# A change to a kernel

A Trainium2 kernel in Tile. Each change is traced through the code before it is run; then its result is given, and at the end why.

## The inputs

From the reference program:

~~~python
D_MODEL = 1024
BATCH = 1
SEQ = 2048
DEPTH = 1
CHUNK = 64
MIX_WIDTH = D_MODEL
RET_WIDTH = MIX_WIDTH // 2
RWKV_WIDTH = MIX_WIDTH - RET_WIDTH
RET_HEADS = 4
RET_HEAD_DIM = RET_WIDTH // RET_HEADS
RWKV_HEAD_DIM = 64
RWKV_HEADS = RWKV_WIDTH // RWKV_HEAD_DIM
DECAY_LORA = 64
AAA_LORA = 64
GATE_LORA = 128
RWKV_COLS = 3 * RWKV_WIDTH + DECAY_LORA + AAA_LORA + GATE_LORA
IN_COLS = 4 * RET_WIDTH + RWKV_COLS
N_GROUPS = 4
EXPERTS_PER_GROUP = 8
N_EXPERTS = N_GROUPS * EXPERTS_PER_GROUP
TOP_K = 2
D_EXPERT = 512
MOE_BLOCK = 128
ROPE_BASE = 10000.0
NORM_EPS = 1e-6
RET_GN_EPS = 1e-5
RWKV_GN_EPS = 64e-5
kernel_name = 'hymba_retnet_rwkv7_hiermoe_block'
_drawn_inputs = setup_inputs
def setup_inputs(seed: int = 0) -> dict:
    key = jax.random.key(seed)
    ks = jax.random.split(key, 24)
    L, D = DEPTH, D_MODEL
    nrm = lambda k, shape, s: jax.random.normal(k, shape, jnp.float32) * s
    return {
        'x': nrm(ks[0], (BATCH, SEQ, D), 1.0),
        'norm1_gain': 1.0 + nrm(ks[1], (L, D), 0.02),
        'w_in': nrm(ks[2], (L, D, IN_COLS), D ** -0.5),
        'ret_gn_gain': 1.0 + nrm(ks[3], (L, RET_WIDTH), 0.02),
        'rwkv_mu': jax.random.uniform(ks[4], (L, RWKV_COLS), jnp.float32),
        'rwkv_w0': nrm(ks[5], (L, RWKV_WIDTH), 0.5) + 0.5,
        'rwkv_w_up': nrm(ks[6], (L, DECAY_LORA, RWKV_WIDTH), 0.5 * DECAY_LORA ** -0.5),
        'rwkv_a0': nrm(ks[7], (L, RWKV_WIDTH), 0.5),
        'rwkv_a_up': nrm(ks[8], (L, AAA_LORA, RWKV_WIDTH), 0.5 * AAA_LORA ** -0.5),
        'rwkv_g_up': nrm(ks[9], (L, GATE_LORA, RWKV_WIDTH), GATE_LORA ** -0.5),
        'rwkv_k_k': 0.85 + nrm(ks[10], (L, RWKV_WIDTH), 0.05),
        'rwkv_k_a': 1.0 + nrm(ks[11], (L, RWKV_WIDTH), 0.05),
        'rwkv_r_k': nrm(ks[12], (L, RWKV_HEADS, RWKV_HEAD_DIM), 0.1),
        'rwkv_gn_gain': 1.0 + nrm(ks[13], (L, RWKV_WIDTH), 0.02),
        'w_out': nrm(ks[14], (L, MIX_WIDTH, D), MIX_WIDTH ** -0.5),
        'norm2_gain': 1.0 + nrm(ks[15], (L, D), 0.02),
        'w_route_group': nrm(ks[16], (L, D, N_GROUPS), D ** -0.5),
        'b_route_group': nrm(ks[17], (L, N_GROUPS), 0.01),
        'w_route_expert': nrm(ks[18], (L, D, N_EXPERTS), D ** -0.5),
        'b_route_expert': nrm(ks[19], (L, N_EXPERTS), 0.01),
        'w_gate': nrm(ks[20], (L, N_EXPERTS, D, D_EXPERT), D ** -0.5),
        'w_up': nrm(ks[21], (L, N_EXPERTS, D, D_EXPERT), D ** -0.5),
        'w_down': nrm(ks[22], (L, N_EXPERTS, D_EXPERT, D), D_EXPERT ** -0.5),
        'final_norm_gain': 1.0 + nrm(ks[23], (D,), 0.02),
    }
def setup_inputs(seed=0):
    import zlib
    import numpy as np
    out = dict(_drawn_inputs(seed))
    spreads = {}
    factors = {'ret_gn_gain': 13.111,
     'rwkv_k_k': 24.046,
     'rwkv_gn_gain': 14.589,
     'b_route_group': 24.42,
     'b_route_expert': 14.198,
     'final_norm_gain': 8.472,
     'norm2_gain': 4.261}
    for name, (base, spread) in spreads.items():
        noise = np.random.default_rng([zlib.crc32(name.encode()), seed]).standard_normal(out[name].shape)
        drawn = base * np.exp(spread * noise) if base else spread * noise
        out[name] = __import__('jax').numpy.asarray(drawn.astype(out[name].dtype))
    for name, factor in factors.items():
        out[name] = (out[name] * factor).astype(out[name].dtype)
    return out
~~~

## The kernel

This version passes the check below. Parts that the changes do not touch are left out, as marked.

~~~python
import math
from contextlib import ExitStack
import numpy as np
import concourse.bass as bass
import concourse.tile as tile
from concourse import mybir
F32 = mybir.dt.float32
F32R = mybir.dt.float32r
BF16 = mybir.dt.bfloat16
I32 = mybir.dt.int32
AF = mybir.ActivationFunctionType
ALU = mybir.AluOpType
AX = mybir.AxisListType
PSUM = bass.MemoryType.PSUM
DRAM = bass.MemoryType.DRAM
S = 2048
TS = 2176
D = 1024
G = 512
NG = S // G
SG = 256
C0 = math.exp(-0.5)
ADL, ADB = (0, 1), 0
PRI, PRW, PRF, PRC, PRO = 2000, 10000, 6000, 10000, 0
PB = (2,) * 6 + (1,) * 4
XPL = (1, 3, 5)
NAH = 0
NFS = 6
FB = (2, 2, 2, 2, 2, 2, 2, 1, 1)
NRAW, NSP = 8, ((4, 0, 0), (4, 0, 0), (4, 0, 0))
SPLITS = ("av ap av vp", "av ap av av", "av ap av vp")
PRP, PRQ, PRN, PRA, PRM, PRT = 2000, 7000, 8, 6, 0, 0
RSC = 128.0 ** -0.5
PC = {"mu": (0, 14), "w0": (14, 4), "a0": (18, 4), "k_k": (22, 4), "k_a": (26, 4), "r_k": (30, 4),
      "gn": (34, 4), "rgn": (38, 4)}
CC = {}
def _const_blob():
    p = np.arange(128)
    parts = []
    def add(name, a):
        a = np.asarray(a, np.float32).reshape(128, -1)
        off = sum(x.shape[1] for x in parts)
        CC[name] = (off, a.shape[1])
        parts.append(a)
    same = (p[:, None] // 64 == p[None, :] // 64).astype(np.float32)
    add("ident", np.eye(128))
    add("blk2", 2.0 * same)
    add("sel2", 2.0 * (np.arange(8)[None, None, :] == 2 * np.arange(4)[None, :, None] + (p // 64)[:, None, None]))
    s, t = p[:, None] % 64, p[None, :] % 64
    add("maskp", np.where(p[None, :] < 64, s < t, s <= t))
    g = 1.0 - np.exp2(-5.0 - np.arange(4, dtype=np.float64))
    lg = np.log(g)
    m, n = p[:, None], p[None, :]
    add("scanm", np.broadcast_to((np.arange(128) % 64 != 0).astype(np.float32)[None], (128, 128)))
    cst = np.ascontiguousarray(np.concatenate(parts, 1))
    parts.clear()
    dm = []
    for h in range(4):
        e = np.exp(lg[h] * np.abs(n - m))
        dm.append(np.where((m // 64) <= (n // 64), e, 0.0) * RSC)
    add("dmask", np.concatenate(dm, 1))
    add("qdec", np.stack([np.exp(lg[h] * (p + 1.0)) * RSC for h in range(4)], 1))
    add("kdec", np.stack([np.exp(lg[h] * (127.0 - p)) for h in range(4)], 1))
    return cst, np.ascontiguousarray(np.concatenate(parts, 1)), [float(x) for x in np.exp(lg * 128.0)]
CST, CSG, G128 = _const_blob()
def _xident():
    xi = np.zeros((4, 32, 8, 32), np.float32)
    for q in range(4):
        for r in range(8):
            xi[q, :, r, 4 * r + q] = 1.0
    return xi.reshape(128, 8, 32)
def _const_blob2():
    p = np.arange(128)
    off, parts = {}, []
    def add(name, a):
        a = np.asarray(a, np.float32)
        off[name] = (sum(x.shape[1] for x in parts), a.shape[1])
        parts.append(a)
    add("ident", np.eye(128))
    add("tris", (p[:, None] < p[None, :]))
    add("ones", np.ones((128, 128)))
    add("tokv", np.arange(16)[None, :] * 128 + p[:, None])
    row = lambda a: np.broadcast_to(np.asarray(a, np.float32)[None], (128, len(a)))
    add("i4", row(np.arange(4)))
    add("i8", row(np.arange(8)))
    add("eoff", row(np.arange(32) * float(TS)))
    return np.ascontiguousarray(np.concatenate(parts, 1)), off
CST2, C2 = _const_blob2()
SPARE = np.tile((S + np.arange(TS) % 128).astype(np.float32).reshape(16, -1), (8, 1))
def _rope_tables():
    half = 64
    inv = np.float32(10000.0) ** (-(np.arange(half, dtype=np.float32)) / np.float32(half))
    inv = (10000.0 ** (-np.arange(half, dtype=np.float64) / half)).astype(np.float32)
    ang = (np.arange(S, dtype=np.float32)[None, :] * inv[:, None]).astype(np.float32)
    c, s = np.cos(ang.astype(np.float64)), np.sin(ang.astype(np.float64))
    return (np.concatenate([c, c], 0).astype(np.float32), np.concatenate([s, -s], 0).astype(np.float32))
def build(tc, A, out, dbg=None, phases=3):
    nc = tc.nc
    V, SC, GP, PE, SY = nc.vector, nc.scalar, nc.gpsimd, nc.tensor, nc.sync
    es = ExitStack()
    dram = es.enter_context(tc.tile_pool(name="dram", bufs=1, space=DRAM))
    pf_d = dram.tile([14, 128, S], F32, name="pf_d")
    mx_d = dram.tile([8, 128, S], F32, name="mx_d")
    h_d = dram.tile([S + 128, D], F32, name="h_d")
    xt_d = dram.tile([S, D], F32, name="xt_d")
    tab_d = dram.tile([32 * TS, 1], F32, name="tab_d")
    tw_d = dram.tile([32 * TS, 1], F32, name="tw_d")
    nl_d = dram.tile([16, 32, 32, 32], F32, name="nl_d")
    xl_d = dram.tile([16, 32, 32, 32], F32, name="xl_d")
    def mk(lab):
        if dbg is not None:
            dbg.setdefault("marks", []).append((lab, int(nc.get_next_instruction_name()[2:])))
    def mm(o, l, r, start=True, stop=True):
        PE.matmul(o, l, r, start=start, stop=stop)
    def rsqrt(pool, v, n, tag):
        y = pool.tile([128, n], F32, name=f"rs_y{n}", tag=f"rsy{n}")
        t = pool.tile([128, n], F32, name=f"rs_t{n}", tag=f"rst{n}")
        hx = pool.tile([128, n], F32, name=f"rs_h{n}", tag=f"rsh{n}")
        V.tensor_scalar(y.bitcast(I32), v.bitcast(I32), 1, None, op0=ALU.arith_shift_right)
        V.tensor_scalar(y.bitcast(I32), y.bitcast(I32), -1.0, float(0x5F3759DF), op0=ALU.mult, op1=ALU.add)
        V.tensor_scalar(hx, v, -0.5, None, op0=ALU.mult)
        for _ in range(3):
            V.tensor_tensor(t, y, y, op=ALU.mult)
            V.tensor_tensor(t, t, hx, op=ALU.mult)
            V.scalar_tensor_tensor(y, t, 1.5, y, op0=ALU.add, op1=ALU.mult)
        return y
    def split_w(hl, raw):
        SC.copy(hl[:, 0], raw)
        V.tensor_tensor(hl[:, 1], raw, hl[:, 0].bitcast(F32), op=ALU.subtract)
    def split_ps(ps, dst_h, dst_l):
        SC.copy(dst_h, ps)
        V.tensor_tensor(dst_l, ps, dst_h.bitcast(F32), op=ALU.subtract)
    rw, ga = ExitStack(), ExitStack()
    def opener(stack, side):
        return lambda n, b, **kw: stack.enter_context(tc.tile_pool(name=n, bufs=b, side=side, reuse_waits="tile", **kw))
    lp, gp = opener(rw, "left"), opener(ga, "right")
    tr, rp, sm, cp = lp("tr", 8), lp("rp", 1), lp("sm", 2), lp("cp", 1)
    pb, pr, py, pz = lp("pb", 2, space=PSUM), lp("pr", 1, space=PSUM), lp("py", 1, space=PSUM), lp("pz", 1, space=PSUM)
    gc, xp, ntp = gp("gc", 1), gp("xp", 1), gp("ntp", 1)
    wh, wr, ev, rk, rc = gp("wh", 3), gp("wr", 4), gp("ev", 3), gp("rk", 2), gp("rc", 4)
    pj, pkb = gp("pj", 2, space=PSUM), gp("pk", 1, space=PSUM)
    if True:
        cst = cp.tile([128, CST.shape[1]], F32, name="cst")
        SY.dma_start(cst, A["cst"])
        csg = gc.tile([128, CSG.shape[1]], F32, name="csg")
        SY.dma_start(csg, A["csg"])
        def cc(n, t=cst):
            o, w = CC[n]
            return t[:, o:o + w]
        ident, blk2, sel2, maskp = cc("ident"), cc("blk2"), cc("sel2"), cc("maskp")
        scanm, dmask, qdec, kdec = cc("scanm"), cc("dmask", csg), cc("qdec", csg), cc("kdec", csg)
        pcol = cp.tile([128, 42], F32, name="pcol")
        SY.dma_start(pcol, A["pcol"])
        def pcl(n, i):
            o, _ = PC[n]
            return pcol[:, o + i:o + i + 1]
        def pcr(n):
            o, w = PC[n]
            return pcol[:, o:o + w]
        pd = cp.tile([128, 14 + 4 * 4], F32, name="pd")
# ... lines 161 to 166 left out
        hrg = cp.tile([128, 4], F32, name="hrg")
        V.tensor_scalar(hrg, pcr("rgn"), 0.5, None, op0=ALU.mult)
        hrk = cp.tile([128, 4], F32, name="hrk")
        V.tensor_scalar(hrk, pcr("r_k"), 0.5, None, op0=ALU.mult)
        lw = cp.tile([128, 2, 512], F32, name="lw")
# ... lines 172 to 174 left out
        g1c = cp.tile([128, 8], F32, name="g1c")
        SY.dma_start(g1c, A["g1c"])
        prevc = cp.tile([128, 14], F32, name="prevc")
        V.memset(prevc, 0.0)
        epsn = cp.tile([128, 1], F32, name="epsn")
        V.memset(epsn, 1e-6)
        sbd = cp.tile([128, 4, 128], F32, name="sbd")
        V.memset(sbd, 0.0)
        srt = gc.tile([128, 4, 128], F32, name="srt")
        V.memset(srt, 0.0)
        inv_ = [cp.tile([128, 4, 2, 128], F32, name=f"inv{i}") for i in range(2)]
        for b_ in inv_:
            GP.memset(b_, 0.0)
        mbd = cp.tile([128, 4, 128], F32, name="mbd")
        GP.memset(mbd, 0.0)
        wbd = cp.tile([128, 4, 128], F32, name="wbd")
        GP.memset(wbd, 0.0)
        def soon():
            return tc.high_priority(offset=PRI)
        def wchunk(src):
            raw = wr.tile([128, 512], F32, name="wraw")
            SY.dma_start(raw, src)
            hl = wh.tile([128, 2, 512], F32R, name="whl")
            with soon():
                SC.copy(hl[:, 0], raw)
                V.tensor_tensor(hl[:, 1], raw, hl[:, 0].bitcast(F32), op=ALU.subtract)
            return hl
        def gemm_fm(i, nT):
            ps = pj.tile([128, 512], F32, name="pj")
            for kh in range(2):
                hl = wchunk(A["win"][i, :, kh * 512:(kh + 1) * 512])
                for k in range(4):
                    wa, wb = (hl[:, z, k * 128:(k + 1) * 128] for z in range(2))
                    n = nT[kh * 4 + k]
                    mm(ps, wa, n[:, 0], kh + k == 0, False)
                    mm(ps, wa, n[:, 1], False, False)
                    mm(ps, wb, n[:, 0], False, kh == 1 and k == 3)
            return ps
        def gemm_v(i, nT):
            ps = [pj.tile([128, 2, 256], F32, name="pj") for _ in range(2)]
# ... lines 215 to 226 left out
        XN = {}
        def norm_a(g):
            ss = sm.tile([128, 4, 2], F32, name="ss1")
            for tt in range(4):
                r0 = g * G + tt * 128
                if g == 0:
                    xr = ntp.tile([128, 2, 512], F32, name=f"nT{tt}")
                    SY.dma_start(xr.rearrange("p z c -> p (z c)"), A["x"][r0:r0 + 128, :])
                for hf in range(2):
                    if g == 0:
                        xt = xr[:, hf]
                    else:
                        xt = ev.tile([128, 512], F32, name="ev")
# ... lines 240 to 242 left out
            for k in range(8):
                xs.append(xp.tile([128, 512], F32, name=f"x{k}"))
                SY.dma_start(xs[k], A["xt"][k * 128:(k + 1) * 128, g * G:(g + 1) * G])
            v = sm.tile([128, 4], F32, name="v1")
# ... lines 247 to 249 left out
        def norm_b(g):
            (xs, rs), nT = XN.pop(g), []
            ps = pj.tile([128, 512], F32, name="pj")
            for tt in range(4):
                mm(ps[:, tt * 128:(tt + 1) * 128], rs[:, tt:tt + 1].to_broadcast([128, 128]), ident, tt == 0, tt == 3)
            rsb = ev.tile([128, 512], F32, name="ev")
            with soon():
                SC.copy(rsb, ps)
            for k in range(8):
                n = ntp.tile([128, 2, 512], F32R, name=f"nT{k}")
# ... lines 260 to 266 left out
        def rwkv_proj(g, nT):
            for ti in (12, 13, 4, 5, 6, 7, 0, 1, 2, 3, 8, 9, 10, 11):
                ps = gemm_fm(12 + ti, nT)
                fo = ev.tile([128, 512], F32, name="ev")
# ... lines 271 to 282 left out
        def head_center(y, nh, hd, eps, sq):
            y3 = y.rearrange("p (h d) -> p h d", h=nh)
            s1 = sm.tile([128, nh], F32, name=f"hs{nh}", tag=f"hs{nh}")
            V.tensor_reduce(s1, y3, axis=AX.X, op=ALU.add)
            V.tensor_scalar(s1, s1, -1.0 / hd, None, op0=ALU.mult)
            GP.tensor_tensor(y3, y3, s1[:, :, None].to_broadcast([128, nh, hd]), op=ALU.add)
            SC.activation(sq, y, AF.Square)
            v1 = sm.tile([128, nh], F32, name=f"hv{nh}", tag=f"hv{nh}")
            V.tensor_reduce(v1, sq.rearrange("p (h d) -> p h d", h=nh), axis=AX.X, op=ALU.add)
            V.tensor_scalar(v1, v1, 1.0 / hd, eps, op0=ALU.mult, op1=ALU.add)
            rs = rsqrt(sm, v1, nh, "hn")
            GP.tensor_tensor(y3, y3, rs[:, :, None].to_broadcast([128, nh, hd]), op=ALU.mult)
        ST, FN = {}, {}
        def rwkv_prep(u):
            t0 = u * 128
            mk(f'prep{u}')
            ar = rp.tile([128, 4, 2, 128], F32, name="ar", bufs=2)
            pt = rp.tile([128, 4, 2, 2, 128], F32, name="pt", bufs=2)
            bkt = rp.tile([128, 2, 512], F32, name="bkt", bufs=2)
            uv = rp.tile([128, 2, 512], F32, name="uv", bufs=2)
            bon = rp.tile([128, 4, 128], F32, name="bon", bufs=3)
            wc = rp.tile([128, 4, 2], F32, name="wc", bufs=2)
            def tmp(tag="tr", **kw):
                return tr.tile([128, 512], F32, name=tag, tag=tag, **kw)
            f3 = lambda x: x.rearrange("p (f t) -> p f t", f=4)
            c8 = lambda x: x.rearrange("p (c t) -> p c t", t=64)
            lo = tr.tile([128, 128], F32, name="lo", bufs=1)
            lg = tr.tile([128, 128], F32, name="lg", bufs=3)
            kt, rt, vt = tmp(), tmp(), tmp()
            SY.dma_start(lo, pf_d[12, :, t0:t0 + 128])
            SY.dma_start(lg, pf_d[13, :, t0:t0 + 128])
            for dst, b in ((kt, 4), (rt, 0), (vt, 8)):
                SY.dma_start(f3(dst), pf_d[b:b + 4, :, t0:t0 + 128].rearrange("f p t -> p f t"))
            psw = pb.tile([128, 4, 128], F32, name="pb")
            for i in range(4):
                mm(psw[:, i], lw[0:64, 0, i * 128:(i + 1) * 128], lo[0:64], i == 0, i == 3)
            psa = pb.tile([128, 4, 128], F32, name="pb")
            for i in range(4):
                mm(psa[:, i], lw[64:128, 0, i * 128:(i + 1) * 128], lo[64:128], i == 0, i == 3)
            sg_, ta, kkr, kk2 = tmp(), tmp(), tmp(), tmp()
            for i in range(4):
                SC.activation(f3(sg_)[:, i], psw[:, i], AF.Tanh, bias=hw0[:, i:i + 1], scale=0.5)
# ... lines 325 to 327 left out
            GP.tensor_scalar(sg_, sg_, 0.5, 0.5, op0=ALU.mult, op1=ALU.add)
            iw, wt = tmp(), sg_
            for i in range(4):
                V.tensor_tensor_scan(f3(iw)[:, i], scanm, f3(sg_)[:, i], 0.0, op0=ALU.mult, op1=ALU.add)
            SC.activation(wt, iw, AF.Exp, scale=-C0)
            SC.activation(iw, iw, AF.Exp, scale=C0)
            pss = pb.tile([128, 8], F32, name="pb")
            for i in range(4):
                mm(pss, f3(kk2)[:, i], sel2[:, i * 8:(i + 1) * 8], i == 0, i == 3)
            inv8 = sm.tile([128, 8], F32, name="inv8")
# ... lines 338 to 340 left out
            psi = pb.tile([128, 4, 128], F32, name="pb")
# ... lines 342 to 349 left out
            bk = tr.tile([128, 8, 128], F32, name="bk", bufs=1)
# ... lines 351 to 363 left out
            psb = pb.tile([128, 4, 128], F32, name="pb")
            mm(psb.rearrange("p f t -> p (f t)"), blk2, rt)
            V.tensor_tensor(bon, psb, f3(vt), op=ALU.mult)
            psv = pb.tile([128, 512], F32, name="pb")
# ... lines 368 to 376 left out
            for i in range(0, 4, 2):
                for h in range(2):
                    hs = slice(h * 64, h * 64 + 64)
                    psp = pb.tile([128, 4, 128], F32, name="pb")
# ... lines 381 to 386 left out
                pst = pb.tile([128, 2, 2, 128], F32, name="pb")
# ... lines 388 to 396 left out
            ln = rp.tile([128, 32, 32], F32, name="ln")
            xl = rp.tile([128, 8, 32], F32, name="xl")
            tm = rp.tile([128, 80], F32, name="tm")
# ... lines 400 to 411 left out
        def rwkv_inv(u):
# ... lines 413 to 416 left out
            t1s = rp.tile([128, 4, 32], F32, name="t1s")
            t2s = rp.tile([128, 4, 32], F32, name="t2s")
# ... lines 419 to 426 left out
            ps = py.tile([128, 3, 4, 32], F32, name="psi")
# ... lines 428 to 439 left out
        def rwkv_chain(u):
# ... lines 441 to 443 left out
            for c in range(2):
                psr = pr.tile([128, 8, 64], F32, name="psr")
# ... lines 446 to 449 left out
                rs_ = rp.tile([128, 4, 64], F32, name="rs_")
# ... lines 451 to 453 left out
                if c == 0:
                    yt = tr.tile([128, 512], F32, name="yt", bufs=2)
                SC.copy(yt[c * 64:c * 64 + 64], psr[64:128].rearrange("p h v -> p (h v)"))
                psu = pz.tile([128, 4, 64], F32, name="psz")
# ... lines 458 to 462 left out
                pss_ = pz.tile([128, 4, 128], F32, name="psz")
# ... lines 464 to 469 left out
                psy = [q.tile([128, 4, 64], F32, name=n)[0:64] for q, n in ((pz, "psz"), (pr, "psr"))]
# ... lines 471 to 477 left out
        def rwkv_fin(u):
# ... lines 479 to 482 left out
            head_center(yt, 8, 64, 64e-5, py.tile([128, 512], F32, name="psi"))
            psn = py.tile([128, 4, 128], F32, name="psi")
# ... lines 485 to 489 left out
            psg = py.tile([128, 4, 128], F32, name="psi")
# ... lines 491 to 494 left out
        VT = {}
        def ret_head(g, h, nT, cs_t, sn_t):
            def rope(ps, nm):
                t1 = rk.tile([128, 512], F32, name=nm)
                t_2 = ev.tile([128, 512], F32, name="ev")
                with soon():
                    V.tensor_tensor(t1, ps, cs_t, op=ALU.mult)
                    V.tensor_tensor(t_2[0:64], ps[64:128], sn_t[64:128], op=ALU.mult)
                    V.tensor_tensor(t_2[64:128], ps[0:64], sn_t[0:64], op=ALU.mult)
                GP.tensor_tensor(t1, t1, t_2, op=ALU.add)
                return t1
            kT = rope(gemm_fm(4 + h, nT), "kT")
            qT = rope(gemm_fm(h, nT), "qT")
            gs = rk.tile([128, 512], F32, name="gs")
# ... lines 509 to 512 left out
            if h % 2 == 0:
                vtm = gc.tile([128, 4, 256], F32, name="vtm")
# ... lines 515 to 523 left out
        def core(g, h, kT, qT, gs, vtm):
# ... lines 525 to 527 left out
            pst = pk.tile([128, 4, 128], F32, name=pkn)
            for b in range(4):
                PE.transpose(pst[:, b], kT[:, b * 128:(b + 1) * 128], ident)
            ktm = rc.tile([128, 4, 128], F32, name="rc")
            SC.activation(ktm, pst, AF.Copy, scale=kdec[:, h:h + 1])
            pss = pk.tile([128, 4, 128], F32, name=pkn)
# ... lines 534 to 536 left out
            sT = rc.tile([128, 4, 128], F32, name="rc")
            V.tensor_tensor(sT, pss, dmask[:, None, h * 128:(h + 1) * 128].to_broadcast([128, 4, 128]), op=ALU.mult)
            psk = pk.tile([128, 4, 128], F32, name=pkn)
            for b in range(4):
                mm(psk[:, b], ktm[:, b], vtm[:, b, vs], b == 0, b == 3)
            sb = rc.tile([128, 4, 128], F32, name="rc")
# ... lines 543 to 546 left out
            psy = pk.tile([128, 512], F32, name=pkn)
# ... lines 548 to 550 left out
            y = rc.tile([128, 512], F32, name="rc")
            SC.activation(y, psy, AF.Copy, scale=qdec[:, h:h + 1])
            psy = pk.tile([128, 512], F32, name=pkn)
# ... lines 554 to 556 left out
            head_center(y, 4, 128, 1e-5, pk.tile([128, 512], F32, name=pkn))
            psn = pk.tile([128, 512], F32, name=pkn)
            for b in range(4):
                PE.transpose(psn[:, b * 128:(b + 1) * 128], y[:, b * 128:(b + 1) * 128], ident)
            mo = rc.tile([128, 512], F32, name="rc")
# ... lines 562 to 564 left out
        for g in range(NG):
# ... lines 566 to 589 left out
            cs_t = gc.tile([128, 512], F32, name="cs_t")
            sn_t = gc.tile([128, 512], F32, name="sn_t")
# ... lines 592 to 599 left out
    p2, wo_ = ExitStack(), ExitStack()
    lp, kp, gp = opener(p2, "left"), opener(p2, "right"), opener(wo_, "right")
    rwp, tpp, accl = lp("rwp", NRAW), lp("tpp", 2, space=PSUM), lp("accl", 3, space=PSUM)
    k2, s2, accr = kp("k2", 1), kp("s2", 2), kp("accr", 3, space=PSUM)
    mrp, wop7, wop, hxp, xhp, mtp = gp("mrp", 2), gp("wop7", 1), gp("wop", 1), gp("hxp", 3), gp("xhp", 2), gp("mtp", 2)
    if True:
        ct = k2.tile([128, CST2.shape[1]], F32, name="ct")
# ... lines 607 to 610 left out
        g2b = k2.tile([128, D], F32, name="g2b")
        SY.dma_start(g2b, A["g2"].broadcast_to([128, D]))
        wrt = k2.tile([128, 8, 36], F32, name="wrt")
        SY.dma_start(wrt, A["wr"])
        brt = k2.tile([128, 36], F32, name="brt")
        SY.dma_start(brt, A["br"].broadcast_to([128, 36]))
        wgt = k2.tile([128, 16, 2], F32, name="wgt")
        base = k2.tile([128, 32], F32, name="base")
        V.tensor_copy(base, eoff)
        g2c = k2.tile([128, 8], F32, name="g2c")
        SY.dma_start(g2c, A["g2c"])
        V.tensor_tensor(wrt, wrt, g2c[:, :, None].to_broadcast([128, 8, 36]), op=ALU.mult)
        fill = hxp.tile([128, 2, TS // 16], F32, name="w4")
# ... lines 624 to 629 left out
        wo = [(wop7 if k == 7 else wop).tile([128, 2, 1024], F32R, name=f"wo{k}") for k in range(8)]
        for k in range(7, -1, -1):
            for hf in range(2):
                raw = mrp.tile([128, 512], F32, name="mraw")
# ... lines 634 to 636 left out
        def w4(t):
            return rwp.tile([128, D], F32, name="raw") if t >= PRN else hxp.tile([128, D], F32, name="w4")
        def tile2(t):
            r0 = t * 128
            mT = []
            for z in range(1, -1, -1):
                raw = mrp.tile([128, 512], F32, name="mraw").rearrange("p (k t) -> p k t", k=4)
                SY.dma_start(raw, mx_d[z * 4:z * 4 + 4, :, r0:r0 + 128].rearrange("k p t -> p k t"))
                m = mtp.tile([128, 2, 4, 128], F32R, name="mT")
# ... lines 646 to 649 left out
            ps = [accr.tile([128, 512], F32, name="acc") for _ in range(2)]
# ... lines 651 to 662 left out
        def post(tiles):
            t0, n = tiles[0][0], len(tiles)
            ss = s2.tile([128, 2, 2], F32, name="ss")[:, 0:n]
            psl = tpp.tile([128, n, 36], F32, name="tp")
            for q, (t, hx) in enumerate(tiles):
                xT = []
                for hf in range(2):
                    ps = accl.tile([128, 4, 128], F32, name="acc") if t >= PRA else tpp.tile([128, 4, 128], F32, name="tp")
                    for k in range(4):
                        PE.transpose(ps[:, k], hx[:, (hf * 4 + k) * 128:(hf * 4 + k + 1) * 128], ident)
                    xT.append(xhp.tile([128, 4, 128], F32, name="xh"))
                    SC.copy(xT[hf], ps)
                for hf in range(2):
                    sq = xhp.tile([128, 512], BF16, name="sq", bufs=1)
# ... lines 677 to 680 left out
            def sm_(nm, *shape, dt=F32, **kw):
                return s2.tile([128, 2, *shape], dt, name=nm, **kw)[:, 0:n]
            def over(x, m):
                return x[:, :, None].to_broadcast([128, n, m])
            def row(x, m):
                return x[:, None, :].to_broadcast([128, n, m])
# ... lines 687 to 689 left out
            rs = rsqrt(s2, v, n, "n2")
            lg = sm_("lg", 36, bufs=1)
            V.tensor_tensor(lg, psl, over(rs, 36), op=ALU.mult)
            V.tensor_tensor(lg, lg, row(brt, 36), op=ALU.add)
            def first(val, m_, iot, nm):
                m = sm_(nm + "m")
                V.tensor_reduce(m, val, axis=AX.X, op=ALU.max)
                eq = sm_(nm + "e", m_)
                V.tensor_tensor(eq, val, over(m, m_), op=ALU.is_equal)
                V.scalar_tensor_tensor(eq, eq, -64.0, row(iot, m_), op0=ALU.mult, op1=ALU.add)
                i = sm_(nm + "i")
                V.tensor_reduce(i, eq, axis=AX.X, op=ALU.min)
                V.tensor_tensor(eq, eq, over(i, m_), op=ALU.is_equal)
                return m, eq
            gl = lg[:, :, 0:4]
            gm, goh = first(gl, 4, i4, "g")
            gob = goh[:, :, :, None].to_broadcast([128, n, 4, 8])
            ie = sm_("ie", 4, 8, bufs=1)
            V.tensor_tensor(ie, lg[:, :, 4:36].rearrange("p n (g j) -> p n g j", g=4), gob, op=ALU.mult)
            ig = sm_("ig", 8)
            V.tensor_reduce(ig, ie.rearrange("p n g j -> p n j g"), axis=AX.X, op=ALU.add)
            m1, oh1 = first(ig, 8, i8, "a")
            ng = sm_("ng", 8)
            V.tensor_scalar(ng, oh1, -1.0, 1.0, op0=ALU.mult, op1=ALU.add)
            V.tensor_tensor(ng, ng, ig, op=ALU.mult)
            V.scalar_tensor_tensor(ng, oh1, -3.0e38, ng, op0=ALU.mult, op1=ALU.add)
            m2, oh2 = first(ng, 8, i8, "b")
            oh = s2.tile([128, 2, 2, 32], F32, name="oh", bufs=1)[:, :, 0:n]
            for j, o in enumerate((oh1, oh2)):
                V.tensor_tensor(oh[:, j].rearrange("p n (g j) -> p n g j", g=4), gob,
                                o[:, :, None, :].to_broadcast([128, n, 4, 8]), op=ALU.mult)
            os_ = sm_("os", 32, bufs=1)
            V.tensor_tensor(os_, oh[:, 0], oh[:, 1], op=ALU.add)
            psc = tpp.tile([128, n + 1, 32], F32, name="tp")
            for q in range(n + 1):
                for i in range(min(q + 1, n)):
                    mm(psc[:, q], tris if i == q else ones, os_[:, i], q == 0, q == n and i == n - 1)
            ps_ = sm_("ps", 32, bufs=1)
            V.tensor_tensor(ps_, psc[:, 0:n], row(base, 32), op=ALU.add)
            V.tensor_tensor(base, base, psc[:, n], op=ALU.add)
            sl = s2.tile([128, 2, 2], F32, name="sl")[:, :, 0:n]
            for j in range(2):
                V.tensor_tensor(oh[:, j], oh[:, j], ps_, op=ALU.mult)
                V.tensor_reduce(sl[:, j], oh[:, j], axis=AX.X, op=ALU.add)
            si = s2.tile([128, 2, 2], I32, name="si")[:, :, 0:n]
            V.tensor_copy(si, sl)
            for q in range(n):
                for j in range(2):
                    GP.indirect_dma_start(out=tab_d, out_offset=bass.IndirectOffsetOnAxis(ap=si[:, j, q:q + 1], axis=0),
                                          in_=tokv[:, t0 + q:t0 + q + 1], in_offset=None)
            ge = sm_("ge", 4)
            V.tensor_tensor(ge, gl, over(gm, 4), op=ALU.subtract)
            SC.activation(ge, ge, AF.Exp)
            gp = sm_("gp")
            V.tensor_reduce(gp, ge, axis=AX.X, op=ALU.add)
            dl = sm_("dl")
            V.tensor_tensor(dl, m2, m1, op=ALU.subtract)
            SC.activation(dl, dl, AF.Exp)
            den = sm_("den")
            V.scalar_tensor_tensor(den, dl, 1.0, gp, op0=ALU.add, op1=ALU.mult)
            V.reciprocal(wgt[:, t0:t0 + n, 0], den)
            V.tensor_tensor(wgt[:, t0:t0 + n, 1], wgt[:, t0:t0 + n, 0], dl, op=ALU.mult)
            for q in range(n):
                for j in range(2):
                    GP.indirect_dma_start(out=tw_d, out_offset=bass.IndirectOffsetOnAxis(ap=si[:, j, q:q + 1], axis=0),
                                          in_=wgt[:, t0 + q, j:j + 1], in_offset=None)
            for q, (t, hx) in enumerate(tiles):
                V.scalar_tensor_tensor(hx, hx, rs[:, q:q + 1], g2b, op0=ALU.mult, op1=ALU.mult)
                SY.dma_start(xt_d[t * 128:(t + 1) * 128, :], hx)
        t, PEND = 0, []
        for n in PB:
            tiles = []
            for _ in range(n):
                mk(f"wout{t}")
                tiles.append((t, tile2(t)))
                t += 1
            PEND.append(tiles)
            if len(PEND) > 1:
                mk(f"post{PEND[0][0][0]}")
                with tc.high_priority(offset=PRP):
                    post(PEND.pop(0))
        ET = mybir.EngineType
        MS = {ET.PE, ET.Activation, ET.DVE, ET.Pool}
        mk("post15")
        first = ExitStack()
        first.enter_context(tc.manual_schedule(engines={ET.DVE}))
        with tc.high_priority(offset=PRP):
            post(PEND.pop(0))
        wo_.close()
        gp = opener(p2, "right")
        hlp = lp("hlp", 11)
        xbp, hdp, htp, yop, xtp, tmp = gp("xbp", 1), gp("hdp", 1), gp("htp", 2), gp("yop", 2), gp("xtp", 2), gp("tmp", 2)
        xbs = [xbp.tile([128 - 64 * i, D], F32, name=f"xb{i}") for i in range(2)]
        hd1 = xbp.tile([64, 512], F32, name="hd1")
        for t in (*xbs, hd1):
            GP.memset(t, 0.0)
        zr = xbp.tile([128, 512], BF16, name="zr")
        GP.memset(zr, 0.0)
        RAW, LD = [], []
        def raw_load(src):
            raw = rwp.tile([128, D], F32, name="raw")
            ld = SY.dma_start(raw.rearrange("p (k c) -> p k c", k=src.shape[1]) if len(src.shape) == 3 else raw, src)
            if LD:
                tc.add_manual_dep(ld.ins, LD.pop().ins.name, mybir.DependencyInfo(
                    mybir.DependencyClass.Sync, mybir.DependencyReason.DATA))
            RAW.append(raw)
        def chunk(hi, lo):
            raw = RAW.pop(0)
            hl = hlp.tile([128, 2, 1024], F32R, name="hl")
            (SC.copy if hi is SC else hi.tensor_copy)(hl[:, 0], raw)
            lo.tensor_tensor(hl[:, 1], raw, hl[:, 0].bitcast(F32), op=ALU.subtract)
            return hl
        SPL = [[(V if a == "v" else SC, GP if b == "p" else V) for a, b in p.split()] for p in SPLITS]
        def stage_src(st):
            e, w = st
            if w < 2:
                src = A["wg" if w == 0 else "wu"][e]
                return [src[c * 256:(c + 1) * 256, :].rearrange("(k p) c -> p k c", p=128) for c in range(4)]
            return [A["wd"][e][c * 128:(c + 1) * 128, :] for c in range(4)]
        stages = [(0, 0), (0, 1)]
        for e in range(1, 32):
            stages += [(e, 0), (e, 1), (e - 1, 2)]
        stages.append((31, 2))
        SRC = [(si, c, s_) for si, st in enumerate(stages) for c, s_ in enumerate(stage_src(st))]
        CH = {si: [] for si in range(len(stages))}
        NL = [0, 0]
        def loads(n):
            while NL[0] < min(n, len(SRC)):
                raw_load(SRC[NL[0]][2])
                NL[0] += 1
        def splits(n, first=False):
            for _ in range(n):
                if NL[1] < len(SRC):
                    si, c, _s = SRC[NL[1]]
                    CH[si].append(chunk(*((SC, V) if first else SPL[stages[si][1]][c])))
                    NL[1] += 1
                    if not first:
                        loads(NL[1] + NRAW)
        loads(NRAW)
        splits(NFS, True)
        first.close()
        mk("tab")
        tb, tw = ([k2.tile([32, 128 - 64 * b], F32, name=f"{n}{b}") for b in range(2)] for n in ("tb", "tw"))
        for x, d in ((tb, tab_d), (tw, tw_d)):
            for b in range(2):
                SY.dma_start(x[b], d.rearrange("(e s) o -> e (s o)", e=32)[:, b * 128:b * 64 + 128])
        def turned(x, dt, nm):
            n, m = x.shape
            ps = tpp.tile([m, n], F32, name="tp")
            PE.transpose(ps, x, ident[0:n, 0:n])
            y = k2.tile([m, n], dt, name=nm)
            V.tensor_copy(y, ps)
            return y
        ti = [turned(tb[b], I32, f"ti{b}") for b in range(2)]
        ws = [turned(tw[b], F32, f"ws{b}") for b in range(2)]
        cnt = k2.tile([1, 4, 32], F32, name="cnt")
        V.tensor_tensor(cnt[:, 0], base[0:1], eoff[0:1], op=ALU.subtract)
        V.tensor_scalar(cnt[:, 1], cnt[:, 0], 128.5, None, op0=ALU.is_gt)
        V.tensor_scalar(cnt[:, 2], cnt[:, 0], 192.5, None, op0=ALU.is_gt)
        V.tensor_copy(cnt[:, 3], cnt[:, 2])
        for j in range(1, 15):
            V.scalar_tensor_tensor(cnt[:, 3], cnt[:, 0], 128.0 * j + 192.5, cnt[:, 3], op0=ALU.is_gt, op1=ALU.add)
        cni = k2.tile([1, 3, 32], I32, name="cni")
        V.tensor_copy(cni, cnt[:, 1:4])
        anyf = k2.tile([1, 1], F32, name="anyf")
        V.tensor_reduce(anyf, cnt[:, 3], axis=AX.X, op=ALU.add)
        anyi = k2.tile([1, 1], I32, name="anyi")
        V.tensor_copy(anyi, anyf)
        ET = mybir.EngineType
        TP, XT, FL = [tpp.tile([128, 512], F32, name="tp") for _ in range(2)], {}, {}
        for p_ in TP:
            V.memset(p_, 0.0)
        def tp():
            TP.reverse()
            return TP[0]
        def flag(eng, e):
            if (eng, e) not in FL:
                FL[eng, e] = eng.value_load(cni[0:1, 0, e:e + 1], min_val=0, max_val=1)
            return FL[eng, e]
        def more(eng, e):
            return tc.Switch({ET.PE if eng is PE else ET.Pool: flag(eng, e)}, n=2)
        def gather(b, e):
            def go():
                return GP.indirect_dma_start(out=xbs[b], out_offset=None, in_=xt_d,
                                             in_offset=bass.IndirectOffsetOnAxis(ap=ti[b][:, e:e + 1], axis=0),
                                             bounds_check=S - 1, oob_is_err=False)
            if b == 0:
                return go()
            for arm in more(GP, e):
                if arm == 1:
                    go()
        def idle(ps):
            mm(ps[:, 0:8], zr[:, 0:128], zr[:, 0:8])
        def turn(e, hf):
            if hf == 0:
                XT[0, e] = xtp.tile([128, 2, 8, 128], F32R, name="xT0", bufs=2)
            xT = XT[0, e]
            ps = tp().rearrange("p (k t) -> p k t", k=4)
            hs = slice(hf * 4, hf * 4 + 4)
            for k in range(4):
                PE.transpose(ps[:, k], xbs[0][:, (hf * 4 + k) * 128:(hf * 4 + k + 1) * 128], ident)
            split_ps(ps, xT[:, 0, hs], xT[:, 1, hs])
        def turn64(src, n, e, nm, pool, **kw):
            xT = pool.tile([128, n, 128], F32R, name=nm, **kw)
            p0 = tp()
            ps = p0.rearrange("p (k t) -> p k t", t=64)[:, 0:n]
            for arm in more(PE, e):
                if arm == 1:
                    for k in range(n):
                        PE.transpose(ps[:, k], src[:, k * 128:(k + 1) * 128], ident[0:64, 0:64])
                else:
                    idle(p0)
            split_ps(ps, xT[:, :, 0:64], xT[:, :, 64:128])
            return xT
        def turn1(e):
            XT[1, e] = turn64(xbs[1], 8, e, "xT1", xtp, bufs=1)
            if e + 1 < 32:
                gather(1, e + 1)
        PS, HT, HD = {}, {}, []
        def pair(ps, lhs, hl, wa_of, nk):
            for k in range(nk):
                wa, wb = wa_of(hl, k)
                if k == 0:
                    mm(ps, lhs[:, k], wa, True, False)
                mm(ps[0:64], lhs[:, k, 0:64], wb, False, False)
                if k:
                    mm(ps, lhs[:, k], wa, False, k == nk - 1)
        def w_in(hl, k):
            return (hl[k // 2][:, z, (k % 2) * 512:(k % 2 + 1) * 512] for z in range(2))
        def w_dn(n):
            return lambda hl, k: (hl[k][:, z, n * 512:(n + 1) * 512] for z in range(2))
        def mms(st, hl, pss, half):
            e, w = st
            n = 4 if w < 2 else 2
            for k in range(half * n, half * n + n):
                first, last = k == 0, k == 2 * n - 1
                if w < 2:
                    wa, wb = w_in(hl, k)
                    xT = XT[0, e]
                    mm(pss[0], xT[:, 0, k], wa, first, False)
                    mm(pss[0], xT[:, 1, k], wa, False, False)
                    mm(pss[0], xT[:, 0, k], wb, False, last)
                else:
                    hT = HT[2 * e]
                    for n_ in range(2):
                        wa, wb = w_dn(n_)(hl, k)
                        mm(pss[n_], hT[:, 0, k], wa, first, False)
                        mm(pss[n_], hT[:, 1, k], wa, False, False)
                        mm(pss[n_], hT[:, 0, k], wb, False, last)
        def mms64(st, hl, pss):
            e, w = st
            if w < 2:
                pair(pss[0], XT[1, e], hl, w_in, 8)
            else:
                for n in range(2):
                    pair(pss[n], HT[2 * e + 1], hl, w_dn(n), 4)
        def rows64(ps, dst, w=None):
            t = tmp.tile([64, 512], F32, name="lo64")
            SC.copy(t, ps[64:128])
            if w is None:
                V.tensor_tensor(dst, ps[0:64], t, op=ALU.add)
            else:
                V.tensor_tensor(t, ps[0:64], t, op=ALU.add)
                SC.activation(dst, t, AF.Copy, scale=w)
        GT = {}
        def gate(i):
            pg = PS.pop((i, 0))[0]
            if i % 2 == 0:
                hd = hdp.tile([128, 512], F32, name="hd0")
                SC.activation(hd, pg, AF.Silu)
            else:
                hd = hd1
                rows64(pg, hd)
                SC.activation(hd, hd, AF.Silu)
            GT[i] = hd
        def hidden(i):
            hd, pu = GT.pop(i), PS.pop((i, 1))[0]
            if i % 2 == 0:
                V.tensor_tensor(hd, hd, pu, op=ALU.mult)
            else:
                up = tmp.tile([64, 512], F32, name="up")
                rows64(pu, up)
                V.tensor_tensor(hd, hd, up, op=ALU.mult)
            HD.append((i, hd))
        def hidden_turn(i, hd):
            if i % 2 == 0:
                ps = tp().rearrange("p (k t) -> p k t", k=4)
                for k in range(4):
                    PE.transpose(ps[:, k], hd[:, k * 128:(k + 1) * 128], ident)
                HT[i] = htp.tile([128, 2, 4, 128], F32R, name="hT0")
                split_ps(ps, HT[i][:, 0], HT[i][:, 1])
            else:
                HT[i] = turn64(hd, 4, i // 2, "hT1", htp)
        def result(i):
            e, b = divmod(i, 2)
            pn = PS.pop((i, 2))
            yo = yop.tile([64 if b else 128, D], F32, name=f"yo{b}")
            for n in range(2):
                o, w = yo[:, n * 512:(n + 1) * 512], ws[b][:, e:e + 1]
                if b:
                    rows64(pn[n], o, w)
                else:
                    SC.activation(o, pn[n], AF.Copy, scale=w)
            ADD.append((SI[0] + ADL[b], b, e, yo))
        def add_result(b, e, yo):
            if b == 0:
                add_rows(yo, ti[0][:, e:e + 1])
            else:
                for arm in more(GP, e):
                    if arm == 1:
                        add_rows(yo, ti[1][:, e:e + 1])
        def add_rows(y, idx):
            GP.indirect_dma_start(out=h_d, out_offset=bass.IndirectOffsetOnAxis(ap=idx, axis=0), in_=y, in_offset=None,
                                  bounds_check=S + 127, compute_op=ALU.add)
        ADD, SI = [], [0]
        def evict(st):
            e, w = st
            for b in range(2):
                i = 2 * e + b
                if w == 0:
                    gate(i)
                if w == 1:
                    hidden(i)
                if w == 2:
                    result(i)
                    HT.pop(i)
        mk("moe")
        g0 = gather(0, 0)
        gather(1, 0)
        LD.append(g0)
        loads(NL[1] + NRAW)
        for hf in range(2):
            turn(0, hf)
        gather(0, 1)
        turn1(0)
        AL, na = [accl.tile([128, 512], F32, name="acc") for _ in range(3)], 0
        for p_ in AL:
            V.memset(p_, 0.0)
        with tc.manual_schedule(engines=MS):
            def adds(si):
                while ADD and ADD[0][0] <= si:
                    add_result(*ADD.pop(0)[1:])
            for si, st in enumerate(stages):
                SI[0] = si
                e, w = st
                if si:
                    evict(stages[si - 1])
                if si == len(stages) - 4:
                    gfb = k2.tile([128, D], F32, name="gfb", tag="g2b")
                    SC.dma_start(gfb, A["gf"].broadcast_to([128, D]))
                hl = CH.pop(si)
                nps = 2 if w == 2 else 1
                PS[(2 * e, w)] = [accr.tile([128, 512], F32, name="acc") for _ in range(nps)]
                PS[(2 * e + 1, w)] = [AL[(na + i) % 3] for i in range(nps)]
                na += nps
                n0, n1, n2 = NSP[w]
                if ADB:
                    adds(si)
                splits(n0)
                if not ADB:
                    adds(si)
                for half in range(2):
                    mms(st, hl, PS[(2 * e, w)], half)
                    if w == 1 and e + 1 < 32:
                        turn(e + 1, half)
                    elif w == 2 and half and e < 30:
                        turn1(e + 2)
                    elif HD:
                        hidden_turn(*HD.pop(0))
                    if si == 2 and half:
                        turn1(1)
                    splits(n1 if half == 0 else n2)
                if w == 1 and e + 2 < 32:
                    gather(0, e + 2)
                pz_ = PS[(2 * e + 1, w)]
                for arm in more(PE, e):
                    if arm == 1:
                        mms64(st, hl, pz_)
                    else:
                        for p_ in pz_:
                            idle(p_)
            evict(stages[-1])
            adds(len(stages) + 9)
        mk("over")
        nov = nc.values_load(anyi[0:1, 0:1], min_val=0, max_val=32)
        with tc.If(nov > 0):
            with tc.For_i(0, 32, 1) as e:
                nb = nc.values_load(cni[0:1, 2, bass.ds(e, 1)], min_val=0, max_val=15)
                with tc.For_i(0, nb, 1) as j:
                    tc_ = s2.tile([128, 2], F32, name="tc_")
                    for z, d in enumerate((tab_d, tw_d)):
                        SY.dma_start(tc_[:, z:z + 1], d[bass.ds(e * TS + j * 128 + 192, 128), :])
                    to = s2.tile([128, 1], I32, name="to")
                    V.tensor_copy(to, tc_[:, 0:1])
                    xb = xbs[0]
                    GP.indirect_dma_start(out=xb, out_offset=None, in_=xt_d,
                                          in_offset=bass.IndirectOffsetOnAxis(ap=to, axis=0),
                                          bounds_check=S - 1, oob_is_err=False)
                    xT = xtp.tile([128, 8, 128], F32, name="xT1", bufs=1)
                    for hf in range(2):
                        ps = tp().rearrange("p (k t) -> p k t", k=4)
                        for k in range(4):
                            PE.transpose(ps[:, k], xb[:, (hf * 4 + k) * 128:(hf * 4 + k + 1) * 128], ident)
                        V.tensor_copy(xT[:, hf * 4:hf * 4 + 4], ps)
                    pgu = [accr.tile([128, 512], F32, name="acc") for _ in range(2)]
                    for m, wn in enumerate(("wg", "wu")):
                        for k in range(8):
                            w = xtp.tile([128, 2, 8, 128], F32, name="xT0").rearrange("p z k t -> p (z k t)")[:, 0:512]
                            SY.dma_start(w, A[wn][bass.ds(e, 1), k * 128:(k + 1) * 128, :].rearrange("o p c -> (o p) c"))
                            mm(pgu[m], xT[:, k], w, k == 0, k == 7)
                    hd = hdp.tile([128, 512], F32, name="hd0")
                    SC.activation(hd, pgu[0], AF.Silu)
                    V.tensor_tensor(hd, hd, pgu[1], op=ALU.mult)
                    ps = tp().rearrange("p (k t) -> p k t", k=4)
                    for k in range(4):
                        PE.transpose(ps[:, k], hd[:, k * 128:(k + 1) * 128], ident)
                    hT = htp.tile([128, 4, 128], F32, name="hT1")
                    V.tensor_copy(hT, ps)
                    py_ = AL[0:2]
                    for k in range(4):
                        w = xtp.tile([128, 2, 8, 128], F32, name="xT0").rearrange("p z k t -> p (z k t)")[:, 0:D]
                        SY.dma_start(w, A["wd"][bass.ds(e, 1), k * 128:(k + 1) * 128, :].rearrange("o p c -> (o p) c"))
                        for n in range(2):
                            mm(py_[n], hT[:, k], w[:, n * 512:(n + 1) * 512], k == 0, k == 3)
                    yo = yop.tile([128, D], F32, name="yo0")
                    for n in range(2):
                        V.tensor_scalar(yo[:, n * 512:(n + 1) * 512], py_[n], tc_[:, 1:2], None, op0=ALU.mult)
                    add_rows(yo, to)
        mk("fin")
        t0 = 0
        for NB in FB:
            ss = s2.tile([128, NB], F32, name=f"ssf{NB}")
            HF = []
            for i in range(NB):
                t = t0 + i
                ht = hlp.tile([128, 2, D], F32, name="hl")
                HF.append(ht[:, 0])
                SY.dma_start(HF[i], h_d[t * 128:(t + 1) * 128, :])
                SC.activation(ht[:, 1], HF[i], AF.Square, accum_out=ss[:, i:i + 1])
            V.tensor_scalar(ss, ss, 1.0 / D, 1e-6, op0=ALU.mult, op1=ALU.add)
            rs = rsqrt(s2, ss, NB, "nf")
            for i in range(NB):
                t = t0 + i
# ... lines 1133 to 1162 left out
def kernel(**inputs):
# ... lines 1164 to 1168 left out
    for name, a in prepare(inputs).items():
        arrays[f"in_{name}_dram"] = a
        aps[name] = nc.dram_tensor(f"in_{name}_dram", a.shape, mybir.dt.from_np(a.dtype), kind="ExternalInput").ap()
    out = nc.dram_tensor("out_0_dram", (S, D), F32, kind="ExternalOutput").ap()
# ... lines 1173 to 1177 left out
~~~

## The check

Each version is built for the chip and then run in the instruction-level simulator with its race detector on. The run must end, and the outputs must be finite and agree with the reference within bounds. A version can fail by a data race, a semaphore race, a deadlock, NaN or inf, wrong values, a read of memory that it has not written, or a refusal by the build. The simulator fills memory that was never written with NaN and refuses most reads of bytes that still belong to an earlier tile. Tile gives a tile its slot at its first write; tiles of one tag take their slots in the order in which the code first writes them, while other ready work may be reordered; a deadlock over slots is found when the kernel is built.

## Change 1, to the kernel above

~~~diff
--- before.py
+++ after.py
@@ -20,14 +20,15 @@
 NG = S // G
 SG = 256
 C0 = math.exp(-0.5)
-ADL, ADB = (0, 1), 0
+ADL, ADB, NXS = (0, 1), 0, 2
+YB, TB, HB = (2, 1), 1, 13
 PRI, PRW, PRF, PRC, PRO = 2000, 10000, 6000, 10000, 0
 PB = (2,) * 6 + (1,) * 4
 XPL = (1, 3, 5)
 NAH = 0
 NFS = 6
 FB = (2, 2, 2, 2, 2, 2, 2, 1, 1)
-NRAW, NSP = 8, ((4, 0, 0), (4, 0, 0), (4, 0, 0))
+NRAW, NSP = 7, ((4, 0, 0), (4, 0, 0), (4, 0, 0))
 SPLITS = ("av ap av vp", "av ap av av", "av ap av vp")
 PRP, PRQ, PRN, PRA, PRM, PRT = 2000, 7000, 8, 6, 0, 0
 RSC = 128.0 ** -0.5
@@ -777,8 +778,8 @@
             post(PEND.pop(0))
         wo_.close()
         gp = opener(p2, "right")
-        hlp = lp("hlp", 11)
-        xbp, hdp, htp, yop, xtp, tmp = gp("xbp", 1), gp("hdp", 1), gp("htp", 2), gp("yop", 2), gp("xtp", 2), gp("tmp", 2)
+        hlp = lp("hlp", HB)
+        xbp, hdp, htp, yop, xtp, tmp = gp("xbp", 1), gp("hdp", 1), gp("htp", 2), gp("yop", 2), gp("xtp", 2), gp("tmp", TB)
         xbs = [xbp.tile([128 - 64 * i, D], F32, name=f"xb{i}") for i in range(2)]
         hd1 = xbp.tile([64, 512], F32, name="hd1")
         for t in (*xbs, hd1):
@@ -983,7 +984,7 @@
         def result(i):
             e, b = divmod(i, 2)
             pn = PS.pop((i, 2))
-            yo = yop.tile([64 if b else 128, D], F32, name=f"yo{b}")
+            yo = yop.tile([64 if b else 128, D], F32, name=f"yo{b}", bufs=YB[b])
             for n in range(2):
                 o, w = yo[:, n * 512:(n + 1) * 512], ws[b][:, e:e + 1]
                 if b:
@@ -1043,6 +1044,7 @@
                 PS[(2 * e + 1, w)] = [AL[(na + i) % 3] for i in range(nps)]
                 na += nps
                 n0, n1, n2 = NSP[w]
+                n0 += si < NXS
                 if ADB:
                     adds(si)
                 splits(n0)
~~~

### Trace

1. Hunks in order.
- `NXS = 2`, `YB = (2, 1)`, `TB = 1`, `HB = 13`: new constants.
- `NRAW` 8 to 7: slots of tag "raw" in `rwp`, and the look-ahead in `loads(...)`.
- `hlp` 11 to 13 slots, tag "hl", [128,2,1024], 8 KiB each; `tmp` 2 to 1 slot for "lo64" and "up".
- `yo0` keeps 2 slots, `yo1` gets 1.
- `n0 += si < NXS`: stages 0 and 1 split 5 chunks instead of 4.

2. Space, per partition. `hlp` +2×8 = +16 KiB. `rwp` −4 KiB. `tmp` −2×2 = −4 KiB. `yo1` −4 KiB. Net +4 KiB = 4096 bytes. Pools live in the MoE phase:
- Left: `rwp` 7×4096 = 28672; `hlp` 13×8192 = 106496. Sum 135168.
- `xbp`: 4096+4096+2048+1024 = 11264. `hdp` 2048. `htp`: hT0 2×4096, hT1 2×2048 = 12288. `yop` 8192+4096 = 12288. `xtp`: xT0 2×8192, xT1 4096 = 20480. `tmp` 4096. Sum 62464.
- `k2`: ct has 128×3+16+4+8+32 = 444 columns, 1776; g2b 4096; wrt 1152; brt 144; wgt 128; base 128; g2c 32; tb/tw 2×(512+256) = 1536; ti/ws 512; cnt 512; cni 384; anyf/anyi 64. About 10480 with padding.
- `s2`: lg 288, ie 256, oh 512, os 256, ps 256, plus small two-slot tags, about 1.8 KiB more. About 3400.
Total about 211500. The Trainium skill, "SBUF — State Buffer", gives about 208 KiB usable. Margin about 1,300 bytes; some `s2`/`k2` lines are left out, so the sum is not exact. On printed lines it fits.

3. Chunk bookkeeping. 96 stages, 384 chunks. `splits(NFS, True)` makes chunks 0..5. `hl = CH.pop(si)` precedes `splits(n0)`. Before the change, stage 0 pops CH[0] (0..3) and splits 6..9; CH[1] then holds 4..7. After: stage 0 splits 6..10, stage 1 splits 11..15, stage 2 splits 16..19, stage s≥1 ends at chunk 4s+11. Stage s needs 4s..4s+3, which were made by stage s−2 at the latest for s≥3; stage 1 needs 4..7 (done in stage 0), stage 2 needs 8..11 (done in stage 1). `CH[si].append` never targets a popped key, since the lowest index at stage s is at least 4s+4. End: stage 93 splits 380..383; stages 94 and 95 are stopped by `if NL[1] < len(SRC)`. Every stage sees four chunks.

4. Do 13 "hl" slots suffice? Chunk j takes the slot of chunk j−13. Stage 0: 6..10, eleven live, no wait. Stage 1: 11, 12 free; 13..15 need 0..2, read in stage 0. Stage s≥2: chunks 4s+8..4s+11 need 4s−5..4s−2, belonging to stages s−2 and s−1. Their matmuls (`mms`, `mms64`) come earlier in program order than the splits. Chunk 4s−1 and the four of stage s are not required. No split waits on a matmul of its own stage, so the in-order Activation, DVE and Pool queues under `manual_schedule` never block on later PE work. Twelve live ahead plus one spare. One group of the "fin" loop uses at most 2.

5. "raw" with 7 slots. `loads(NRAW)` issues 0..6; six splits consume 0..5. `loads(NL[1] + NRAW)` issues up to index 12: live 6..12, seven tiles. Load 7 reuses slot 0, released by split 0, and carries the manual dependency on `g0`; `g0` needs `ti[0]`, whose Sync DMAs precede it and need no raw slot. Each later split j issues load j+7, needing raw j, just read. `RAW.pop(0)` is never empty. `w4(t)` also draws on "raw" for t≥8: with `PEND`, groups (8,9),(10,11) give four live, under seven. The `tile2` lines are left out. During the last `post`, tile 15 holds one slot; load 6 can wait for its release, which `post` gives ahead of the splits in program order.

6. `tmp` with one slot. In `rows64`, `t` is written by `SC.copy`, read by `V.tensor_tensor`, and with `w` by `SC.activation`, all within the call; the next "lo64" write follows in order. "up" is a separate tag: written in `rows64(pu, up)`, read by `V.tensor_tensor(hd, hd, up...)` at once. Only one of each is live.

7. `yo1` with one slot. Down stage (e,2) sits at index 3e+4; `result` runs in `evict` at si = 3e+5, and `ADD` gets si+1 for b=1. `adds(3e+6)` issues the read inside the `more(GP, e)` switch. The next `yo1` is written at si = 3e+8. For e=30: stage 94, evicted at si=95, tagged 96. Stage (31,2) is 95; `evict(stages[-1])` runs after the loop, before `adds(len(stages) + 9)`. So `result(61)` writes yo1 at si=95, `adds(95)` pops only b=0 of e=30 (tag 95), and b=1 (tag 96) stays. Then `result(63)` allocates a second `yo1` while the first has its reader still unissued. Stage list check: last entries (31,0)=92, (31,1)=93, (30,2)=94, (31,2)=95. Confirmed.

8. Consequence. The write of yo1(31) by `SC.activation` needs the single slot, released after the Pool `add_rows` of yo1(30). That add is first in `ADD` order: (96,1,30), then (95,0,31), (96,1,31). It depends on yo1(30), `ti[1]`, the switch's flag from `cni` and earlier `h_d` adds. Pool has no instruction in the final `evict`, so its queue reaches that add without waiting on Activation. Activation blocks until then; yo0(31) was written before. No cycle among engine queues. The remaining risk is the switch block being ordered after the waiting write at build time; the switch names only Pool, and the printed lines show no such ordering.

9. Weighing. The riskiest points are the second `yo1` in step 8, closed by `adds(len(stages) + 9)` popping e=30 first on Pool, and the margin of about 1,300 bytes in step 2. No certain fault follows; a pass is forecast, with deadlock or lack of space as the alternatives.

Verdict before the run: it passes the check (chance of passing: 57 in 100).

### Result

The version passed the check.

## Why change 1 passed

A near version deadlocked:

~~~text
DeadlockException: Deadlock detected!
Tile hl_16029 (needed by I-16030, InstTensorCopy from kernel.py::799) is waiting for a slot of tag 'hl' (without tag= or offset=, a tile's tag is its name) of pool 'hlp' (bufs=11); all of that tag's slots are held by hl_15860, hl_15865, hl_15870, hl_15924, hl_15929, hl_15934, hl_15939, hl_15944, hl_16014, hl_16019, hl_16024.
Tile raw_16032 (needed by I-16033, InstDMACopy from kernel.py::791) is waiting for a slot of tag 'raw' (without tag= or offset=, a tile's tag is its name) of pool 'rwp' (bufs=8); all of that tag's slots are held by raw_15927, raw_15932, raw_15937, raw_15942, raw_15947, raw_16017, raw_16022, raw_16027.
[cut]
~~~

From that version to this one:

~~~diff
--- before.py
+++ after.py
@@ -22,4 +22,5 @@
 C0 = math.exp(-0.5)
 ADL, ADB, NXS = (0, 1), 0, 2
+YB, TB, HB = (2, 1), 1, 13
 PRI, PRW, PRF, PRC, PRO = 2000, 10000, 6000, 10000, 0
 PB = (2,) * 6 + (1,) * 4
@@ -28,5 +29,5 @@
 NFS = 6
 FB = (2, 2, 2, 2, 2, 2, 2, 1, 1)
-NRAW, NSP = 8, ((4, 0, 0), (4, 0, 0), (4, 0, 0))
+NRAW, NSP = 7, ((4, 0, 0), (4, 0, 0), (4, 0, 0))
 SPLITS = ("av ap av vp", "av ap av av", "av ap av vp")
 PRP, PRQ, PRN, PRA, PRM, PRT = 2000, 7000, 8, 6, 0, 0
@@ -778,6 +779,6 @@
         wo_.close()
         gp = opener(p2, "right")
-        hlp = lp("hlp", 11)
-        xbp, hdp, htp, yop, xtp, tmp = gp("xbp", 1), gp("hdp", 1), gp("htp", 2), gp("yop", 2), gp("xtp", 2), gp("tmp", 2)
+        hlp = lp("hlp", HB)
+        xbp, hdp, htp, yop, xtp, tmp = gp("xbp", 1), gp("hdp", 1), gp("htp", 2), gp("yop", 2), gp("xtp", 2), gp("tmp", TB)
         xbs = [xbp.tile([128 - 64 * i, D], F32, name=f"xb{i}") for i in range(2)]
         hd1 = xbp.tile([64, 512], F32, name="hd1")
@@ -984,5 +985,5 @@
             e, b = divmod(i, 2)
             pn = PS.pop((i, 2))
-            yo = yop.tile([64 if b else 128, D], F32, name=f"yo{b}")
+            yo = yop.tile([64 if b else 128, D], F32, name=f"yo{b}", bufs=YB[b])
             for n in range(2):
                 o, w = yo[:, n * 512:(n + 1) * 512], ws[b][:, e:e + 1]
~~~

The tightest place is tag "hl". `n0 += si < NXS` moves the splits two chunks ahead: stage s≥2 makes chunks 4s+8..4s+11 before its own matmuls read 4s..4s+3, so twelve tiles are live. `hlp = lp("hlp", HB)` with `HB = 13` covers them, and every split waits only on matmuls of earlier stages. Twelve slots: not run.

The rule comes from the code and the message: a split must not need a slot that its own stage frees through later work on the same engine.

The near version kept `lp("hlp", 11)`. The eleven holders fall in groups of 3, 5 and 3, likely chunks 8..10, 11..15 and 16..18. The waiter hl_16029 is then chunk 19, a "vp" split, which matches InstTensorCopy. It needs chunk 8's slot. `mms64` of stage 2 reads chunk 8 together with `XT[1, e]` from `turn1(1)`, whose `V.tensor_tensor` in `split_ps` likely sits behind the blocked copy under `tc.manual_schedule(engines=MS)`. raw_16032 waits as a consequence: the stalled split keeps its "raw" tile.

In the original passing kernel the same 11 slots held because stage s split only up to 4s+9, ten live.

On a chip. No chip run of this version is shown, and a pass in the simulator leaves that open.

The trace in hindsight. Step 4 decided it: chunks 4s+8..4s+11 take the slots of 4s−5..4s−2, all read in earlier stages, which is the condition the near version broke. Step 2's sum recounts to about 211500 bytes of about 208 KiB, but its `s2` part was an estimate over left-out lines; the build settles that it fits. Step 5's count of live `w4(t)` tiles rested on the left-out `tile2` lines. Step 8 left open how the builder orders the Pool switch against the second `yo1` write; the result settles that no slot deadlock arises there.

To carry over. When a change moves a producer further ahead inside `tc.manual_schedule`, count the tiles of its tag live at the last write of a stage. Check that the slot it needs is freed by work ahead of it and not through work queued later on the same engine.
